# A change to a kernel

A Trainium2 kernel in Tile for eight cores. Each change is traced through the code before it is run; then its result is given, and at the end why.

## The inputs

From the reference program:

~~~python
D_MODEL = 1024
BATCH = 1
SEQ = 512
DEPTH = 2
HEAD_DIM = 64
N_SLOTS = 8
DILATED_GROUPS = ((128, 1), (512, 4), (2048, 16))
N_GROUPS = len(DILATED_GROUPS)
HALF_SPAN = 64
BLK = 64
ATT_WIDTH = N_SLOTS * HEAD_DIM
QKV_WIDTH = N_GROUPS * 3 * ATT_WIDTH
ALIBI_MAX = 8.0
POOL_WINDOWS = (2, 4, 8, 16)
POOL_GROUP = 128
POOL_WIDTH = len(POOL_WINDOWS) * POOL_GROUP
IN_WIDTH = QKV_WIDTH + POOL_WIDTH + 2 * D_MODEL
D_FF = -(-8 * D_MODEL // (3 * 256)) * 256
ALPHA = (2 * DEPTH) ** 0.25
BETA = (8 * DEPTH) ** -0.25
LN_EPS = 1e-5
N_MOD = 6
kernel_name = "hybrid_dilated_attn_pool_deepnorm_adaln"
_drawn_inputs = setup_float32
def setup_float32(seed: int = 0) -> dict:
    key = jax.random.key(0)
    ks = jax.random.split(key, 20)
    f32 = jnp.float32
    nrm = lambda k, shape, s: jax.random.normal(k, shape, f32) * s
    L = DEPTH
    return {
        "x": nrm(ks[0], (BATCH, SEQ, D_MODEL), 1.0),
        "c": nrm(ks[1], (BATCH, D_MODEL), 1.0),
        "w_ada": nrm(ks[2], (L, D_MODEL, N_MOD * D_MODEL), 0.2 * D_MODEL ** -0.5),
        "b_ada": nrm(ks[3], (L, N_MOD * D_MODEL), 0.01),
        "w_in": nrm(ks[4], (L, D_MODEL, IN_WIDTH), D_MODEL ** -0.5),
        "w_pool_mix": nrm(ks[5], (L, len(POOL_WINDOWS), POOL_GROUP, POOL_GROUP), POOL_GROUP ** -0.5),
        "pool_scale": 1.0 + nrm(ks[6], (L, POOL_WIDTH), 0.1),
        "w_att_out": nrm(ks[7], (L, ATT_WIDTH, D_MODEL), ATT_WIDTH ** -0.5),
        "w_pool_out": nrm(ks[8], (L, POOL_WIDTH, D_MODEL), POOL_WIDTH ** -0.5),
        "w_o": nrm(ks[9], (L, D_MODEL, D_MODEL), BETA * D_MODEL ** -0.5),
        "ln1_g": 1.0 + nrm(ks[10], (L, D_MODEL), 0.05),
        "ln1_b": nrm(ks[11], (L, D_MODEL), 0.02),
        "w_ffn_in": nrm(ks[12], (L, D_MODEL, 2 * D_FF), D_MODEL ** -0.5),
        "w_ffn_out": nrm(ks[13], (L, D_FF, D_MODEL), BETA * D_FF ** -0.5),
        "ln2_g": 1.0 + nrm(ks[14], (L, D_MODEL), 0.05),
        "ln2_b": nrm(ks[15], (L, D_MODEL), 0.02),
    }
def setup_float32(seed=0):
    import zlib
    import numpy as np
    out = dict(_drawn_inputs(seed))
    spreads = {}
    factors = {'b_ada': 6.908}
    for name, (base, spread) in spreads.items():
        noise = np.random.default_rng([zlib.crc32(name.encode()), seed]).standard_normal(out[name].shape)
        drawn = base * np.exp(spread * noise) if base else spread * noise
        out[name] = __import__('jax').numpy.asarray(drawn.astype(out[name].dtype))
    for name, factor in factors.items():
        out[name] = (out[name] * factor).astype(out[name].dtype)
    return out
def setup_inputs():
    return {k: jnp.asarray(v).astype(jnp.bfloat16) for k, v in setup_float32(0).items()}
~~~

## The kernel

This version passes the check below. Parts that the changes do not touch are left out, as marked.

~~~python
import contextlib
import itertools
import numpy as np
import ml_dtypes
import concourse.bass as bass
import concourse.tile as tile
from concourse import mybir
BF = mybir.dt.bfloat16
F32 = mybir.dt.float32
ALU = mybir.AluOpType
AF = mybir.ActivationFunctionType
AX = mybir.AxisListType
# ... lines 13 to 31 left out
def _tables():
# ... lines 33 to 61 left out
    for wi, w in enumerate(WINDOWS):
        big = np.zeros((512, 512), np.float64)
        for t in range(512):
            lo, hi = max(t - w // 2, 0), min(t + w // 2, 512)
# ... lines 66 to 75 left out
def kernel(tc, ins, outs):
# ... lines 77 to 83 left out
    eye_d = nc.inline_tensor(eye_np, name="eye")
    pid = nc.sync.partition_id()
    V, A, G, T = nc.vector, nc.scalar, nc.gpsimd, nc.tensor
    with contextlib.ExitStack() as stack:
# ... lines 88 to 91 left out
        rot = stack.enter_context(tc.sbuf_pool(name="rot", bufs=2))
        psp = stack.enter_context(tc.psum_pool(name="psp", bufs=8))
        def ps(name, shape=(128, 512), dt=F32):
            return psp.tile(list(shape), dt, name=name, tag="ps")
# ... lines 96 to 98 left out
        eye = cst.tile([128, 128], BF, name="eye")
        A.dma_start(out=eye[:], in_=eye_d[:, :])
        xin = act.tile([64, D], BF, name="xin")
        nc.sync.dma_start(out=xin[:], in_=ins["x"][0])
        def load_ada(l, ms):
            t = ada[l]
            for m in ms:
                nc.sync.dma_start(out=t[:, m * D : (m + 1) * D], in_=ins["w_ada"][l][:, m * D : (m + 1) * D])
# ... lines 107 to 118 left out
        QK = ((0, 0, 0), (64, 1, 0), (128, 0, 1), (192, 1, 1), (256, 2, 0), (320, 2, 1))
        def load_qk(l, which):
            v, qkv = w_in_view(l)
            if len(w_in) == l:
                w_in.append(wts.tile([128, 8, 896], BF, name=f"w_in{l}", tag="w_in"))
            t = w_in[l]
            for lo, g, j in which:
                nc.sync.dma_start(out=t[:, :, lo : lo + 64], in_=qkv[:, :, g, j, bass.ds(pid * 64, 64)])
# ... lines 127 to 158 left out
        def load_fi(l, i):
            if len(w_fi) == l:
                w_fi.append(wts.tile([128, 8, 2, 352], BF, name=f"w_fi{l}", tag="w_fi", bufs=1))
            v = ins["w_ffn_in"][l].rearrange("(k p) (a n) -> p k a n", p=128, a=2)
            for a in range(2):
                k = slice(4 * i, 4 * i + 4)
                nc.sync.dma_start(out=w_fi[l][:, k, a, :], in_=v[:, k, a, bass.ds(pid * 352, 352)])
        def load_fo(l):
            t = wts.tile([128, 3, D], BF, name=f"w_fo{l}", tag="w_fo", bufs=1)
            for i in range(3):
                n = 96 if i == 2 else 128
                nc.sync.dma_start(out=t[0:n, i, :], in_=ins["w_ffn_out"][l][128 * i : 128 * i + n])
            w_fo.append(t)
        ngate = [0]
        def dma_gate(src):
            t = cst.tile([1, 16], src.dtype, name=f"gate{ngate[0]}")
            ngate[0] += 1
            nc.sync.dma_start(out=t[:], in_=src)
# ... lines 177 to 204 left out
        A.activation(out=th[:], in_=ccol[:], func=AF.Tanh, scale=0.5)
        sc = cst.tile([128, 1], F32, name="sc")
        V.scalar_tensor_tensor(out=sc[:], in0=th[:], scalar=1.0, in1=ccol[:], op0=ALU.add, op1=ALU.mult)
        scb = cst.tile([128, 1], BF, name="scb")
        V.tensor_scalar(out=scb[:], in0=sc[:], scalar1=0.5, scalar2=None, op0=ALU.mult)
# ... lines 210 to 219 left out
        def mod_finish(l, lo, n, every):
            tot = cst.tile([128, 8 * n], F32, name=f"pmt{l}{lo}")
            V.tensor_reduce(out=tot[:], in_=every[:].rearrange("p r f -> p f r"), axis=AX.X, op=ALU.add)
            for m in range(lo, lo + n):
                one = 1.0 if m in (1, 2, 4, 5) else 0.0
                V.scalar_tensor_tensor(
                    out=mod[:, l, m, :], in0=tot[:, (m - lo) * 8 : (m - lo) * 8 + 8], scalar=one, in1=bada[:, l, m, :], op0=ALU.add, op1=ALU.add
                )
        kw = dict(skip_group_check=True)
        def warm(n):
            p = ps(f"warm{next(uid)}")
            for _ in range(n):
                T.matmul(p[:], eye[:], ones[:].unsqueeze(1).to_broadcast([128, 4, 128]), start=True, stop=True)
        class Exchange:
            def __init__(self, **dsts):
                self.dsts, self.names, self.inc = dsts, list(dsts), {}
                self.cm = tc.collective(replica_groups=GROUPS, shared_outs=[t[:] for t in dsts.values()], sems=len(dsts))
# ... lines 237 to 239 left out
            def send(self, name, src, **pattern):
                self.inc[name] = self.cc.remote_dma_broadcast_einops(self.dsts[name][:], src, remote_sem=self.sem(name), **pattern)
            def wait(self, name):
                self.cc.wait_inc(self.sem(name), self.inc.pop(name), acquire=[self.dsts[name][:]])
            def go(self, name, src, **pattern):
                self.send(name, src, **pattern)
# ... lines 246 to 249 left out
        def expand(name, col, tag, eng=G):
            t = cst.tile([128, 8, 32], BF, name=name, tag=tag, bufs=2)
            eng.tensor_copy(t[:], col.unsqueeze(2).to_broadcast([128, 8, 32]))
            return t
        class Prep:
            def __init__(self, name, i, g, b, s1=None, s0=None):
                self.i, self.double, self.name = i, s1 is not None, name
                if self.double:
                    gs = cst.tile([128, 8], F32, name=f"gs{i}")
                    G.tensor_tensor(out=gs[:], in0=g, in1=s1, op=ALU.mult)
                    self.ge = expand(f"ge{name}", gs[:], "ge")
                    G.tensor_copy(wcol[:, :, 0], gs[:])
                    G.tensor_tensor(out=wcol[:, :, 32], in0=bk[:, i, :], in1=s1, op=ALU.mult)
# ... lines 263 to 270 left out
            def rows(self):
                p = ps(f"rw_{self.name}", (128, 8, 128), BF)
                for k in range(8):
                    T.transpose(p[:, k, :], wcol[:, k, :], eye[:])
                t = self.rowst = cst.tile([128, 8, 128], BF, name=f"rows_{self.name}", tag="rowst", bufs=2)
                A.activation(out=t[:], in_=p[:], func=AF.Copy)
        class Boundary:
            def __init__(self, name, h, prep):
                self.name, self.h, self.p = name, h, prep
            def sums_pe(self, xres, rcv):
                yps = self.yps = ps(f"y_{self.name}", (128, 8, 32))
                T.matmul(yps[:], eye[:], xres[:], start=True, stop=False, **kw)
                for r in range(8):
                    T.matmul(yps[:], eye[:], rcv[:, r, :].rearrange("p (m t) -> p m t", m=8), start=False, stop=r == 7, **kw)
            def sums_act(self):
                self.y = rot.tile([128, 2, 8, 32], BF, name="ysq")
                A.activation(out=self.y[:, 0], in_=self.yps[:], func=AF.Copy)
                A.activation(out=self.y[:, 1], in_=self.yps[:], func=AF.Square)
            def sums_dve(self):
                self.yg = rot.tile([128, 8, 32], BF, name="yg")
                V.tensor_tensor(out=self.yg[:], in0=self.y[:, 0], in1=self.p.ge[:], op=ALU.mult)
# ... lines 292 to 295 left out
            def stats(self):
                y, sw = self.y, self.p.double and self.p.stat
                if self.p.double:
                    self.sb = ps(f"sb_{self.name}", (128, 3, 32))
                    for i in range(3):
                        for k in range(8):
                            T.matmul(self.sb[:, i, :], sw[:, i, k, :], y[:, 0, k, :], start=i + k == 0, stop=k == 7, **kw)
                st = self.st = ps(f"st_{self.name}", (128, 3, 32))
                for k in range(8):
                    T.matmul(st[:, 0:2, :], mean_w[:], y[:, :, k, :], start=k == 0, stop=k == 7, **kw)
                if self.p.double:
                    for k in range(8):
                        T.matmul(st[:, 2, :], sw[:, 3, k, :], y[:, 1, k, :], start=False, stop=k == 7, **kw)
            def small(self, n, dt=F32):
                return rot.tile([128, 32], dt, name=n)
            def chain_a(self, mid=None):
# ... lines 312 to 336 stand in the diff
                    mid()
                V.tensor_tensor(out=self.u[:], in0=sb[:, 1, :], in1=sq[:], op=ALU.mult)
                V.tensor_tensor(out=e1[:], in0=e1[:], in1=mp[:], op=ALU.subtract)
                V.tensor_tensor(out=self.u[:], in0=self.u[:], in1=e1[:], op=ALU.add)
            def chain_b(self):
                rb = self.rb = self.small("rb", BF)
                if self.p.double:
                    l2 = self.small("l2")
                    A.activation(out=l2[:], in_=self.u[:], func=AF.Ln)
                    self.r2 = self.small("r2", BF)
# ... lines 347 to 350 left out
                r = self.small("r")
# ... lines 352 to 354 left out
                V.scalar_tensor_tensor(out=mv[0:1, :], in0=self.st[0:1, 0, :], scalar=-1.0, in1=r[0:1, :], op0=ALU.mult, op1=ALU.mult)
                self.v = rot.tile([128, 8, 32], BF, name="v")
                V.tensor_tensor(out=self.v[:], in0=self.yg[:], in1=self.bc(self.rb), op=ALU.mult)
# ... lines 358 to 360 left out
            def bc(self, t):
                return t[:].unsqueeze(1).to_broadcast([128, 8, 32])
            def rows(self):
                q = self.q = ps(f"q_{self.name}", (128, 8, 32))
                for k in range(8):
                    T.matmul(q[:, k, :], self.p.rowst[:, k, :], mvs[self.h][:], start=True, stop=True)
            def output(self):
                q = self.q
                if not self.p.double:
                    o = rot.tile([128, 8, 32], BF, name="o")
                    V.tensor_tensor(out=o[:], in0=self.v[:], in1=q[:], op=ALU.add)
                    return o
                w = rot.tile([128, 8, 32], BF, name="w")
                V.tensor_tensor(out=w[:], in0=self.yg[:], in1=q[:], op=ALU.add)
                V.tensor_tensor(out=w[:], in0=w[:], in1=self.bc(self.r2), op=ALU.mult)
                h = rot.tile([128, 8, 32], BF, name="hown")
# ... lines 377 to 384 stand in the diff
                V.tensor_tensor(out=x[:], in0=cen[:], in1=self.p.ab[:], op=ALU.add)
                return x
        GATHER = dict(repeat="R p f -> S p R f")
        SCATTER = dict(rearrange="R p (S f) -> S p R f")
        def flat(t):
            return t[:].rearrange("p k t -> p (k t)")
        def h_tiles(name):
            return [act.tile([128, 8, 256], BF, name=f"hT{h}_{name}", tag=f"hT{h}", bufs=2) for h in range(2)]
        tx = ps("tx", (128, 8, 64), BF)
        for k in range(8):
            T.transpose(tx[:, k, :], xin[:, k * 128 : (k + 1) * 128], eye[0:64, 0:64])
        txv = tx[:].rearrange("p k (j f) -> p k f j", f=4)
        ey = act.tile([128, 8, 2, 64], BF, name="ey", tag="gts")
        A.activation(out=ey[:, :, 0, :].rearrange("p k (f j) -> p k f j", f=4), in_=txv, func=AF.Copy)
        A.preload_act_table_set(SET_LN)
        V.tensor_tensor(out=ey[:, :, 1, :], in0=ey[:, :, 0, :], in1=ey[:, :, 0, :], op=ALU.mult)
        pmm = mod_partial(0, 0, 2)
        dma_gate(pmm[0:1, 0:16])
        load_qk(0, QK[2:4])
        every0 = cst.tile([128, 8, 16], F32, name="every0")
        hT = h_tiles("l0")
        ex = Exchange(m=every0, h0=hT[0], h1=hT[1])
        ex.go("m", pmm[:], **GATHER)
        est = ps("est", (128, 2, 64))
        for k in range(8):
            T.matmul(est[:], mean_w[:], ey[:, k, :, :], start=k == 0, stop=k == 7)
        tA, tB = ps("tA", (128, 128), BF), ps("tB", (128, 128), BF)
        T.transpose(tA[:], rows[:, 0, :], eye[:])
        T.transpose(tB[:], rows[:, 1, :], eye[:])
        warm(12)
        emsq, ev, er = (cst.tile([128, 64], F32, name=n) for n in ("emsq", "ev", "er"))
        erb = cst.tile([128, 64], BF, name="erb")
        A.activation(out=emsq[:], in_=est[:, 0, :], func=AF.Square)
        V.scalar_tensor_tensor(out=ev[:], in0=est[:, 1, :], scalar=EPS, in1=emsq[:], op0=ALU.add, op1=ALU.subtract)
        A.activation(out=er[:], in_=ev[:], func=AF.Ln)
        A.activation(out=erb[:], in_=er[:], func=AF.Exp, scale=-0.5)
# ... lines 421 to 423 left out
        for h in range(2):
            t = slice(32 * h, 32 * h + 32)
            b832 = lambda a: a.unsqueeze(1).to_broadcast([128, 8, 32])
            ez = rot.tile([128, 8, 32], BF, name="w")
            V.tensor_tensor(out=ez[:], in0=ey[:, :, 0, t], in1=b832(est[:, 0, t]), op=ALU.subtract)
            if h == 0:
                mod_finish(0, 0, 2, every0)
            V.tensor_tensor(out=ez[:], in0=ez[:], in1=b832(erb[:, t]), op=ALU.mult)
            V.tensor_tensor(out=ez[:], in0=ez[:], in1=mod[:, 0, 1, :].unsqueeze(2).to_broadcast([128, 8, 32]), op=ALU.mult)
            hh = rot.tile([128, 8, 32], BF, name="hown")
            V.tensor_tensor(out=hh[:], in0=ez[:], in1=mod[:, 0, 0, :].unsqueeze(2).to_broadcast([128, 8, 32]), op=ALU.add)
            ex.send(f"h{h}", flat(hh), **GATHER)
        dma_gate(hh[0:1, 0, 0:16])
        load_qk(0, QK[4:6])
# ... lines 438 to 446 left out
        load_ada(0, (2, 3, 4, 5))
        load_mid(0, 1)
        for h in range(2):
            x = rot.tile([128, 8, 32], BF, name=f"xres{h}")
            V.tensor_scalar(out=x[:], in0=ey[:, :, 0, 32 * h : 32 * h + 32], scalar1=ALPHA, scalar2=None, op0=ALU.mult)
            xres.append(x)
        biasS = cst.tile([128, 1280], BF, name="biasS")
        biasT = cst.tile([128, 512], BF, name="biasT")
        def make_bias(i):
            for dst, src, n0 in (((biasS, tsd, 1024), (biasT, ttd, 256))[i],):
                for g, (a, b) in ((1, (n0, n0 + 128)), (2, (n0 + 128, n0 + 256)), (0, (0, n0))):
                    V.tensor_scalar(out=dst[:, a:b], in0=src[:, a:b], scalar1=slp[:, g : g + 1], scalar2=None, op0=ALU.mult)
        def gate_col(l, m):
            gc = cst.tile([128, 8], F32, name=f"gc{l}{m}")
            V.tensor_scalar(out=gc[:], in0=mod[:, l, m, :], scalar1=0.5, scalar2=None, op0=ALU.mult)
            return gc
        vo = [act.tile([128, 4, 128], BF, name=f"vo{g}") for g in range(3)]
# ... lines 464 to 471 left out
        V.tensor_tensor(out=prod[:, :, 2:5:2, :], in0=gb3, in1=gb3, op=ALU.mult)
        V.tensor_tensor(out=prod[:, :, 3, :], in0=gb3[:, :, 0, :], in1=gb3[:, :, 1, :], op=ALU.mult)
        psum5 = cst.tile([128, 15], F32, name="psum5")
        V.tensor_reduce(out=psum5[:], in_=prod[:].rearrange("p i j k -> p (i j) k"), axis=AX.X, op=ALU.add)
# ... lines 476 to 506 left out
        class Layer:
            def __init__(self, l):
                self.l = l
                self.kc = act.tile([64, 8, 4, 16], BF, name=f"kc{l}", tag="kc")
                self.vT0 = act.tile([128, 8, 4, 16], BF, name=f"vT0{l}", tag="vT0")
                self.vT1 = act.tile([128, 4, 8, 16], BF, name=f"vT1{l}", tag="vT1")
# ... lines 513 to 515 left out
            def inproj(self, h, b):
                self.evac(h, b, self.mm(h, b))
# ... lines 518 to 524 left out
            def evac(self, h, b, p):
# ... lines 526 to 533 left out
                elif b == 2:
                    A.activation(out=phase(qk2[0][64:128, 256 * h : 256 * h + 256]), in_=pv[0:64], func=AF.Copy)
                    V.tensor_copy(phase(qk2[1][64:128, 256 * h : 256 * h + 256]), pv[64:128])
                elif b == 3:
                    A.activation(out=self.vT0[:, :, f2, :], in_=pv, func=AF.Copy)
                elif b == 4:
                    A.activation(out=self.vT1[:, f2, :, :].rearrange("p e r j -> p r e j"), in_=pv, func=AF.Copy)
                else:
                    A.activation(out=self.gts[:, b - 5, 256 * h : 256 * h + 256], in_=p[:], func=AF.Tanh, scale=0.5)
            def maxima_b(self, half):
                q01, k01 = qk01
                q2, k2 = qk2
                if half == 0:
                    self.mx = rot.tile([128, 4], F32, name="mx")
                pB = ps(f"sB{self.l}{half}")
                for i in range(2):
                    n0, m0 = 16 + 128 * (2 * half + i), 128 * (2 * half + i)
                    T.matmul(pB[:, 256 * i : 256 * i + 128], q01[64:128, n0 : n0 + 128], k01[64:128, n0 : n0 + 128], start=True, stop=True)
                    T.matmul(pB[:, 256 * i + 128 : 256 * i + 256], q2[64:128, m0 : m0 + 128], k2[64:128, m0 : m0 + 128], start=True, stop=True)
                for i in range(2):
                    ph = 2 * half + i
                    junk = rot.tile([128, 256], BF, name="junk")
                    V.tensor_tensor_reduce(
                        out=junk[:], in0=pB[:, 256 * i : 256 * i + 256], in1=biasS[:, 1024:1280], scale=1.0,
                        scalar=-3e38, op0=ALU.add, op1=ALU.max, accum_out=self.mx[:, ph : ph + 1],
                    )
            def maxima_a(self, half):
                q01, k01 = qk01
                mx = self.mx
                pA = ps(f"sA{self.l}{half}")
                for i in range(2):
                    n0 = 16 + 128 * (2 * half + i)
                    for s in range(4):
                        T.matmul(
                            pA[32 * s : 32 * s + 32, 256 * i : 256 * i + 256],
                            q01[0:64, n0 + 32 * s : n0 + 32 * s + 32],
                            k01[0:64, 32 * s : 32 * s + 512].rearrange("d (p w) -> d p w", p=4)[:, :, 0:64],
                            start=True, stop=True,
                        )
                for i in range(2):
                    ph = 2 * half + i
                    junk = rot.tile([128, 256], BF, name="junk")
                    V.tensor_tensor_reduce(
                        out=junk[:], in0=pA[:, 256 * i : 256 * i + 256], in1=biasS[:, 256 * ph : 256 * ph + 256], scale=1.0,
                        scalar=mx[:, ph : ph + 1], op0=ALU.add, op1=ALU.max, accum_out=mx[:, ph : ph + 1],
                    )
                for i in range(2):
                    ph = 2 * half + i
                    V.tensor_scalar(
                        out=dms[ph][:, 16:144], in0=eye[:], scalar1=mx[:, ph : ph + 1], scalar2=-1.0, op0=ALU.mult, op1=ALU.mult
                    )
            def scores(self, half):
# ... lines 586 to 588 left out
                pA, pB = ps(f"tA{l}{half}"), ps(f"tB{l}{half}")
                phs = (2 * half, 2 * half + 1)
                for i, ph in enumerate(phs):
                    T.matmul(
                        pA[:, 256 * i : 256 * i + 256], eye[:], biasT[:, 64 * ph : 64 * ph + 64].unsqueeze(1).to_broadcast([128, 4, 64]),
                        start=i == 0, stop=False, **kw,
                    )
                T.matmul(
                    pB[:].rearrange("p (i n) -> p i n", i=2), eye[:], biasT[:, 256:512].unsqueeze(1).to_broadcast([128, 2, 256]),
                    start=True, stop=False, **kw,
                )
                for i, ph in enumerate(phs):
                    for c in range(4):
                        T.matmul(
                            pA[:, 256 * i + 64 * c : 256 * i + 64 * c + 64], ones[:], dms[ph][:, 32 * c : 32 * c + 64], start=False, stop=False, **kw
                        )
                    T.matmul(
# ... lines 606 to 608 left out
                for i, ph in enumerate(phs):
# ... lines 610 to 614 left out
                    for c in range(4):
                        T.matmul(
# ... lines 617 to 619 left out
                        if c % 2 == 0:
                            o, kx, qx = b[c // 2]
                            T.matmul(o, kx, qx, start=False, stop=True, **kw)
                self.pt = []
                for n, p in (("A", pA), ("B", pB)):
                    t = rot.tile([128, 512], BF, name=f"pt{n}")
# ... lines 626 to 645 stand in the diff
                for c in range(4):
                    v = (0, 1, 1, 2)[c]
                    T.matmul(pp[64:128, 128 * c : 128 * c + 128], u[:, c, :], poolm[:, 128 * v : 128 * v + 128], start=True, stop=True, **kw)
                    oc = pp[64:128, 128 * c : 128 * c + 128].rearrange("p (r f j) -> p r f j", r=2, f=4)
                    if c > 0:
                        T.matmul(oc[:, 0, :, 0:2], u[:, c - 1, :], poolm[:, 384:392], start=False, stop=True, **kw)
                    if c < 3:
                        T.matmul(oc[:, 1, :, 14:16], u[:, c + 1, :], poolm[:, 392:400], start=False, stop=True, **kw)
                A.activation(
                    out=self.ap[64:128].rearrange("p h r e j -> p h r (e j)"), in_=pp[64:128, :].rearrange("p (r h t) -> p h r t", r=8, h=2),
                    func=AF.Copy,
                )
            def values(self, half):
                l = self.l
                ptA, ptB = self.po[half]
                po, pz = ps(f"o{l}{half}", (128, 128)), ps(f"z{l}{half}", (128, 128))
                first = set()
                def mm(i, dst, lhs, cols, src):
                    key = (id(dst), i)
                    T.matmul(dst[64 * i : 64 * i + 64, cols], lhs, src, start=key not in first, stop=False, **kw)
                    first.add(key)
                for g in (1, 2):
                    for dst in (po, pz):
                        for i in range(2):
                            ph = 2 * half + i
                            lhs = vo[g][:, ph, 0:64] if dst is po else ones[:, 0:64]
                            mm(i, dst, lhs, slice(0, 128), ptB[:, 256 * i + 128 * (g - 1) : 256 * i + 128 * g])
                for c in range(4):
                    a, b = (16 if c == 0 else 0), (48 if c == 3 else 64)
                    for dst in (po, pz):
                        for i in range(2):
                            lhs = vo[0][:, c, 0:64] if dst is po else ones[:, 0:64]
                            mm(i, dst, lhs, slice(32 * c - 16 + a, 32 * c - 16 + b), ptA[:, 256 * i + 64 * c + a : 256 * i + 64 * c + b])
                rz = rot.tile([128, 128], F32, name="rz")
                V.reciprocal(rz[:], pz[:])
                for i in range(2):
                    s = slice(64 * i, 64 * i + 64)
                    V.tensor_tensor(
                        out=self.ap[0:64, half, :, i, :], in0=po[s, :].rearrange("p (r j) -> p r j", r=8),
                        in1=rz[s, :].rearrange("p (r j) -> p r j", r=8), op=ALU.mult,
                    )
            def pool_weights(self):
                l = self.l
                pmx = ps(f"pmx{l}", (128, 4, 128), BF)
                for g in range(4):
                    T.transpose(pmx[:, g, :], mix[l][:, g, :], eye[:])
                mixs = rot.tile([128, 4, 128], BF, name="mixs", bufs=1)
                V.tensor_tensor(
                    out=mixs[:], in0=pmx[:], in1=colB[:, 64 + 4 * l : 68 + 4 * l].unsqueeze(2).to_broadcast([128, 4, 128]), op=ALU.mult
                )
                self.mixs = mixs
            def pool_weights2(self):
                l = self.l
                for i in range(2):
                    p = ps(f"pw{l}{i}")
                    for r in range(4 * i, 4 * i + 4):
                        T.matmul(
                            p[64:128, 128 * (r % 4) : 128 * (r % 4) + 128], self.mixs[:, r // 2, 64 * (r % 2) : 64 * (r % 2) + 64],
                            wpo[l][:, r // 2, :], start=True, stop=True,
                        )
                    A.activation(out=wap[l][64:128, 4 * i : 4 * i + 4, :], in_=p[64:128, :].rearrange("p (r n) -> p r n", r=4), func=AF.Copy)
            def project(self, h, apR):
                l = self.l
                ya, yp = ps(f"ya{l}{h}", (128, 256)), ps(f"yp{l}{h}", (128, 256))
# ... lines 710 to 717 stand in the diff
                    )
                    uv.append(t)
# ... lines 720 to 746 stand in the diff
            return [act.tile([128, 8, 8, 32], BF, name=f"{name}{h}", tag=f"part{h}") for h in range(2)]
        def rcv_tiles(name):
            return [act.tile([128, 8, 256], BF, name=f"{name}{h}", tag=f"rcv{h}") for h in range(2)]
        def flat4(t):
            return t[:].rearrange("p s m t -> p (s m t)")
        def ffn_mm(l, h, i, a):
            n = 96 if i == 2 else 128
            hv = hT[h][:].rearrange("p r (k t) -> p r k t", k=8)
            p = ps(f"f{l}{h}{i}{a}", (128, 256))
            for k in range(8):
                T.matmul(p[0:n, :], w_fi[l][:, k, a, 128 * i : 128 * i + n], hv[:, :, k, :], start=k == 0, stop=k == 7)
            return p[0:n, :], n
        def ffn_a(pn):
            p, n = pn
            t = rot.tile([128, 256], BF, name="ft")
            A.activation(out=t[0:n, :], in_=p, func=AF.Tanh, scale=0.5)
            uu = rot.tile([128, 256], BF, name="fu")
            V.scalar_tensor_tensor(out=uu[0:n, :], in0=t[0:n, :], scalar=1.0, in1=p, op0=ALU.add, op1=ALU.mult)
            return uu
        def ffn_b(l, h, i, uu, pn, hid):
            p, n = pn
            hd = act.tile([128, 256], BF, name=f"hid{l}{h}{i}", tag=f"hid{h}{i}")
            V.tensor_tensor(out=hd[0:n, :], in0=uu[0:n, :], in1=p, op=ALU.mult)
            hid.append(hd)
        def ffn_tile(l, h, i, hid):
            uu = ffn_a(ffn_mm(l, h, i, 0))
            ffn_b(l, h, i, uu, ffn_mm(l, h, i, 1), hid)
        def ffn_terms(l, hid):
            def term(i):
                n = 96 if i == 2 else 128
                return (lambda m: w_fo[l][0:n, i, 128 * m : 128 * m + 128]), hid[i][0:n, :]
            return [term(i) for i in range(3)]
# ... lines 779 to 785 left out
        for l in range(L):
            lay = Layer(l)
            def open_a():
# ... lines 789 to 791 left out
                for h, t in enumerate(h_tiles(f"f{l}")):
# ... lines 793 to 797 left out
            if l == 0:
                lay.inproj(0, 0)
                ln_consts()
                make_stat(0)
                make_stat(1)
                for h, b in ((0, 1), (1, 0), (1, 1)):
                    lay.inproj(h, b)
                make_bias(0)
                lay.inproj(0, 2)
# ... lines 807 to 816 stand in the diff
                p01 = lay.mm(0, 1)
                pend.sums_pe(xres_old[1], ex.dsts["r1"])
                lay.evac(0, 1, p01)
                pend.sums_act()
                pend.sums_dve()
# ... lines 822 to 826 left out
                hh = pend.output()
                ex.send("h1", flat(hh), **GATHER)
                p04 = lay.mm(0, 4)
                lay.evac(0, 2, p02)
                lay.evac(0, 3, p03)
                A.preload_act_table_set(SET_EXP)
                lay.evac(0, 4, p04)
# ... lines 834 to 839 stand in the diff
                ex.wait("h1")
                ex.wait("m2")
                ex.close()
                mod_finish(1, 3, 3, ex.dsts["m2"])
                gcs = [gate_col(l, 2), gate_col(l, 5)]
                ex = open_a()
                make_stat(2)
                prep = Prep(f"1{l}", 2 * l, *bnds[2 * l], mod[:, l, 4, :], mod[:, l, 3, :])
                lay.inproj(1, 1)
# ... lines 849 to 875 stand in the diff
            ex.wait("ap0")
            wo_term = lambda m: w_o[l][:, 128 * m : 128 * m + 128]
            parts = part_tiles(f"pa{l}")
            if l == 0:
                ex.wait("m")
# ... lines 881 to 896 stand in the diff
            b0.sums_act()
            if l == 0:
                prep.rows()
                dma_gate(ex.dsts["r0"][0:1, 0, 0:16])
                load_fi(0, 1)
            b0.sums_dve()
            ex.wait("ap1")
            warm(1)
# ... lines 905 to 914 stand in the diff
            if l == 0:
                dma_gate(parts[1][0:1, 0, 6, 0:16])
# ... lines 917 to 922 stand in the diff
            hid = [[], []]
# ... lines 924 to 936 stand in the diff
            fo0 = partial_mm(f"fo{l}0", ffn_terms(l, hid[0]), 0, 2)
            b1.rows()
            hh = b1.output()
            ex.send("h1", flat(hh), **GATHER)
            partial_evac(fo0, parts[0], gcs[1])
            if l == 0:
                pmm = mod_partial(1, 0, 3)
                ex.send("m1", pmm[:], **GATHER)
                ex.wait("h1")
                ex.wait("m1")
                every1 = ex.dsts["m1"]
# ... lines 948 to 955 left out
                    tiles[f"h{h}"] = hN[h]
            else:
                fall = {}
                for h in range(2):
                    for i in range(2):
# ... lines 961 to 971 stand in the diff
                prep = Prep("20", 1, *bnds[1], mod[:, 1, 1, :], mod[:, 1, 0, :])
            else:
                prep = Prep("21", 3, lnv[:, 2, 1, :], lnv[:, 3, 1, :])
            uu = ffn_a(ffn_mm(l, 1, 0, 0))
            xres = [bds[0].residual()]
            ffn_b(l, 1, 0, uu, ffn_mm(l, 1, 0, 1), hid[1])
            prep.rows()
            uu = ffn_a(ffn_mm(l, 1, 1, 0))
            xres.append(bds[1].residual())
            ffn_b(l, 1, 1, uu, ffn_mm(l, 1, 1, 1), hid[1])
            ex.wait("r0")
# ... lines 983 to 988 stand in the diff
            bds[0].sums_act()
            uu = ffn_a(ffn_mm(l, 1, 2, 0))
            bds[0].sums_dve()
            A.preload_act_table_set(SET_LN)
            bds[0].stats()
            fb2 = ffn_mm(l, 1, 2, 1)
            last_hid = lambda: ffn_b(l, 1, 2, uu, fb2, hid[1])
# ... lines 996 to 1002 left out
            hh = bds[0].output()
            if l == 0:
                ex.send("h0", flat(hh), **GATHER)
            partial(f"fo{l}1", ffn_terms(l, hid[1]), parts[1], gcs[1])
            ex.send("r1", flat4(parts[1]), **SCATTER)
            xres_old = xres
            if l == 0:
                ex.wait("h0")
                ex.wait("r1")
                dma_gate(ex.dsts["r1"][0:1, 0, 0:16])
                load_mix(1)
# ... lines 1014 to 1020 stand in the diff
        ov = out[0].rearrange("(r j f) d -> j f r d", r=8, f=4)
        def finish(h, o):
            for i in range(2):
                fin = act.tile([32, 512], BF, name=f"fin{h}{i}", tag=f"hT{h}", bufs=2)
# ... lines 1025 to 1031 stand in the diff
                ex.send(f"o{h}{i}", fin[:], **GATHER)
        def store(h):
            for i in range(2):
                ex.wait(f"o{h}{i}")
                for e, eng in enumerate((nc.sync, nc.scalar)):
                    eng.dma_start(out=ov[:, 2 * h + e, :, 512 * i : 512 * i + 512], in_=fall[f"o{h}{i}"][16 * e : 16 * e + 16])
        finish(0, hh)
        warm(4)
        ex.wait("r1")
        bds[1].sums(xres_old[1], ex.dsts["r1"])
        store(0)
        warm(2)
        bds[1].stats()
        bds[1].chain()
# ... lines 1046 to 1052 stand in the diff
~~~

## The check

Each version is built for the chip and then run in the instruction-level simulator with its race detector on. The run must end, and the outputs must be finite and agree with the reference within bounds. A version can fail by a data race, a semaphore race, a deadlock, NaN or inf, wrong values, a read of memory that it has not written, or a refusal by the build. The simulator fills memory that was never written with NaN and refuses most reads of bytes that still belong to an earlier tile. Tile gives a tile its slot at its first write; tiles of one tag take their slots in the order in which the code first writes them, while other ready work may be reordered; a deadlock over slots is found when the kernel is built.

## Change 1, to the kernel above

~~~diff
--- before.py
+++ after.py
@@ -312,25 +312,27 @@
                 st, mv = self.st, mvs[self.h]
                 msq, v1 = self.small("msq"), self.small("v1")
                 l1 = self.l1 = self.small("l1")
-                A.activation(out=msq[:], in_=st[:, 0, :], func=AF.Square)
+                mb = self.mb = self.small("mb")
                 if not self.p.double:
+                    V.tensor_copy(mb[:], st[:, 0, :])
+                    V.tensor_tensor(out=msq[:], in0=mb[:], in1=mb[:], op=ALU.mult)
                     V.scalar_tensor_tensor(out=v1[:], in0=st[:, 1, :], scalar=EPS, in1=msq[:], op0=ALU.add, op1=ALU.subtract)
                     A.activation(out=l1[:], in_=v1[:], func=AF.Ln)
                     return
                 sb = self.sb
                 mp, c2, e1, sq = (self.small(n) for n in ("mp", "c2", "e1", "sq"))
                 self.u = self.small("u1")
-                self.mb = self.small("mb", BF)
                 V.tensor_copy(c2[:], sb[:, 0, :])
                 V.tensor_scalar(out=mv[64:65, :], in0=sb[64:65, 0, :], scalar1=-1.0, scalar2=None, op0=ALU.mult)
+                V.tensor_copy(mb[:], st[:, 0, :])
                 V.tensor_tensor(out=c2[:], in0=sb[:, 0, :], in1=c2[:], op=ALU.mult)
-                V.tensor_copy(self.mb[:], st[:, 0, :])
+                V.tensor_tensor(out=msq[:], in0=mb[:], in1=mb[:], op=ALU.mult)
+                V.tensor_tensor(out=mp[:], in0=sb[:, 2, :], in1=mb[:], op=ALU.mult)
                 V.scalar_tensor_tensor(out=v1[:], in0=st[:, 1, :], scalar=EPS, in1=msq[:], op0=ALU.add, op1=ALU.subtract)
                 A.activation(out=l1[:], in_=v1[:], func=AF.Ln)
                 A.activation(out=sq[:], in_=l1[:], func=AF.Exp, scale=0.5)
                 A.activation(out=mv[32:33, :], in_=l1[32:33, :], func=AF.Exp, scale=0.5)
                 V.tensor_scalar(out=mv[0:1, :], in0=st[0:1, 0, :], scalar1=-1.0, scalar2=None, op0=ALU.mult)
-                V.tensor_tensor(out=mp[:], in0=sb[:, 2, :], in1=self.mb[:], op=ALU.mult)
                 V.scalar_tensor_tensor(out=e1[:], in0=v1[:], scalar=self.p.c4, in1=st[:, 2, :], op0=ALU.mult, op1=ALU.add)
                 V.tensor_tensor(out=mp[:], in0=mp[:], in1=c2[:], op=ALU.add)
                 if mid is not None:
@@ -377,8 +379,10 @@
                 V.tensor_tensor(out=h[:], in0=w[:], in1=self.p.sh[:], op=ALU.add)
                 return h
             def residual(self):
+                mb = self.small("mbb", BF)
+                V.tensor_copy(mb[:], self.mb[:])
                 cen = rot.tile([128, 8, 32], BF, name="cen")
-                V.tensor_tensor(out=cen[:], in0=self.y[:, 0], in1=self.bc(self.mb), op=ALU.subtract)
+                V.tensor_tensor(out=cen[:], in0=self.y[:, 0], in1=self.bc(mb), op=ALU.subtract)
                 V.tensor_tensor(out=cen[:], in0=cen[:], in1=self.bc(self.rb), op=ALU.mult)
                 V.tensor_tensor(out=cen[:], in0=cen[:], in1=self.p.ag[:], op=ALU.mult)
                 x = rot.tile([128, 8, 32], BF, name=f"xres{self.h}")
@@ -626,20 +630,20 @@
                     A.activation(out=t[:], in_=p[:], func=AF.Exp, scale=0.125)
                     self.pt.append(t)
                 self.po[half] = self.pt
-            def transposes(self):
+            def transposes(self, i):
                 l = self.l
-                self.u = rot.tile([128, 4, 64], BF, name="u", bufs=1)
-                for i, src in enumerate((self.vT0, self.vT1)):
-                    tv = ps(f"tv{l}{i}", (128, 4, 128), BF)
-                    for c in range(4):
-                        t = src[:, 2 * c : 2 * c + 2] if i == 0 else src[:, c : c + 1]
-                        T.transpose(tv[:, c, :], t.rearrange("p a b j -> p (a b j)"), eye[:])
-                    if i == 0:
-                        A.activation(out=self.u[:], in_=tv[:, :, 64:128], func=AF.Copy)
-                        A.activation(out=vo[0][:, :, 0:64], in_=tv[:, :, 0:64], func=AF.Copy)
-                    else:
-                        A.activation(out=vo[1][:, :, 0:64], in_=tv[:, :, 0:64], func=AF.Copy)
-                        A.activation(out=vo[2][:, :, 0:64], in_=tv[:, :, 64:128], func=AF.Copy)
+                src = (self.vT0, self.vT1)[i]
+                tv = ps(f"tv{l}{i}", (128, 4, 128), BF)
+                for c in range(4):
+                    t = src[:, 2 * c : 2 * c + 2] if i == 0 else src[:, c : c + 1]
+                    T.transpose(tv[:, c, :], t.rearrange("p a b j -> p (a b j)"), eye[:])
+                if i == 0:
+                    self.u = rot.tile([128, 4, 64], BF, name="u", bufs=1)
+                    A.activation(out=self.u[:], in_=tv[:, :, 64:128], func=AF.Copy)
+                    A.activation(out=vo[0][:, :, 0:64], in_=tv[:, :, 0:64], func=AF.Copy)
+                else:
+                    A.activation(out=vo[1][:, :, 0:64], in_=tv[:, :, 0:64], func=AF.Copy)
+                    A.activation(out=vo[2][:, :, 0:64], in_=tv[:, :, 64:128], func=AF.Copy)
             def pooling(self):
                 pp = ps(f"pp{self.l}")
                 u = self.u
@@ -710,8 +714,10 @@
                 for r in range(8):
                     T.matmul(ya[:], wap[l][0:64, r, :], apR[0:64, r, :], start=r == 0, stop=r == 7)
                     T.matmul(yp[:], wap[l][64:128, r, :], apR[64:128, r, :], start=r == 0, stop=r == 7)
+                return ya, yp
+            def merge(self, h, y2):
                 uv = []
-                for a, y in enumerate((ya, yp)):
+                for a, y in enumerate(y2):
                     t = rot.tile([128, 256], BF, name=f"uv{a}")
                     V.scalar_tensor_tensor(
                         out=t[:], in0=self.gts[:, a, 256 * h : 256 * h + 256], scalar=1.0, in1=y[:], op0=ALU.add, op1=ALU.mult
@@ -720,27 +726,26 @@
                 merged = rot.tile([128, 256], BF, name="merged")
                 V.tensor_tensor(out=merged[:], in0=uv[0][:], in1=uv[1][:], op=ALU.add)
                 return merged
-        def partial_mm(name, terms, lo=0, hi=4):
+        BANKS = (((0, 1), "v"), ((2, 3), "a"), ((4, 5), "v"), ((6,), "a"), ((7,), "v"))
+        def partial_mm(name, terms, lo=0, hi=5):
             res = []
             for i in range(lo, hi):
                 p = ps(f"{name}{i}")
-                for j in range(2):
-                    m = 2 * i + j
+                for j, m in enumerate(BANKS[i][0]):
                     for n, (lhs, rhs) in enumerate(terms):
                         T.matmul(p[:, 256 * j : 256 * j + 256], lhs(m), rhs, start=n == 0, stop=n == len(terms) - 1)
                 res.append((i, p))
             return res
         def partial_evac(res, part, gc):
             for i, p in res:
-                for j in range(2):
-                    m = 2 * i + j
+                for j, m in enumerate(BANKS[i][0]):
                     dst = part[:, :, m, :]
                     src = p[:, 256 * j : 256 * j + 256].rearrange("p (s t) -> p s t", s=8)
-                    if i % 2 == 1:
+                    if BANKS[i][1] == "a":
                         A.activation(out=dst, in_=src, func=AF.Identity, scale=gc[:, m : m + 1])
                     else:
                         V.tensor_scalar(out=dst, in0=src, scalar1=gc[:, m : m + 1], scalar2=None, op0=ALU.mult)
-        def partial(name, terms, part, gc, lo=0, hi=4):
+        def partial(name, terms, part, gc, lo=0, hi=5):
             for i in range(lo, hi):
                 partial_evac(partial_mm(name, terms, i, i + 1), part, gc)
         def part_tiles(name):
@@ -807,10 +812,9 @@
                 lay.inproj(1, 2)
                 lay.maxima_b(0)
                 lay.maxima_a(0)
-                for b in (3, 4):
-                    lay.inproj(0, b)
-                    lay.inproj(1, b)
+                lay.inproj(0, 3)
                 make_bias(1)
+                lay.inproj(1, 3)
                 ex = open_a()
             else:
                 lay.inproj(0, 0)
@@ -834,6 +838,8 @@
                 pmm = mod_partial(1, 3, 3)
                 ex.send("m2", pmm[:], **GATHER)
                 lay.inproj(0, 5)
+                dma_gate(hh[0:1, 0, 0:16])
+                load_fi(1, 1)
                 xres.append(pend.residual())
                 lay.maxima_b(0)
                 lay.inproj(0, 6)
@@ -849,27 +855,31 @@
                 lay.inproj(1, 2)
                 lay.maxima_a(0)
                 lay.inproj(1, 3)
-                lay.inproj(1, 4)
-            lay.transposes()
+            lay.transposes(0)
             lay.scores(0)
+            if l == 0:
+                lay.inproj(0, 4)
+            lay.inproj(1, 4)
+            lay.transposes(1)
             lay.pooling()
             lay.pool_weights()
-            lay.inproj(0, 5) if l == 0 else lay.inproj(1, 0)
             lay.values(0)
             ex.send("ap0", lay.ap[:, 0].rearrange("p r e j -> p (r e j)"), **GATHER)
-            lay.maxima_b(1)
-            if l == 0:
+            dma_gate(lay.ap[0:1, 0, 0, 0, :])
+            if l == 0:
+                load_fi(0, 0)
+                lay.maxima_b(1)
+                lay.maxima_a(1)
+                lay.inproj(0, 5)
+                lay.inproj(0, 6)
+                lay.pool_weights2()
                 pmm = mod_partial(0, 2, 4)
                 ex.send("m", pmm[:], **GATHER)
+            else:
+                load_fo(1)
+                lay.inproj(1, 0)
+                lay.maxima_b(1)
                 lay.maxima_a(1)
-                lay.inproj(0, 6)
-                lay.pool_weights2()
-                dma_gate(lay.ap[0:1, 0, 0, 0, :])
-                load_fi(0, 0)
-            else:
-                lay.maxima_a(1)
-                dma_gate(lay.ap[0:1, 0, 0, 0, :])
-                load_fo(1)
                 lay.inproj(1, 5)
                 lay.pool_weights2()
                 prep.rows()
@@ -881,16 +891,16 @@
                 mod_finish(0, 2, 4, ex.dsts["m"])
                 gcs = [gate_col(l, 2), gate_col(l, 5)]
                 prep = Prep(f"1{l}", 2 * l, *bnds[2 * l], mod[:, l, 4, :], mod[:, l, 3, :])
-            mg = [lay.project(0, ex.dsts["ap0"])]
-            lay.inproj(1, 5 if l == 0 else 6)
+            mg = [lay.merge(0, lay.project(0, ex.dsts["ap0"]))]
+            lay.scores(1)
             partial(f"wo{l}0", [(wo_term, mg[0][:])], parts[0], gcs[0])
             ex.send("r0", flat4(parts[0]), **SCATTER)
-            lay.scores(1)
+            lay.inproj(1, 5 if l == 0 else 6)
+            lay.values(1)
+            ex.send("ap1", lay.ap[:, 1].rearrange("p r e j -> p (r e j)"), **GATHER)
             if l == 0:
                 lay.inproj(1, 6)
             A.preload_act_table_set(SET_LN)
-            lay.values(1)
-            ex.send("ap1", lay.ap[:, 1].rearrange("p r e j -> p (r e j)"), **GATHER)
             b0, b1 = bds = [Boundary(f"1{l}{h}", h, prep) for h in range(2)]
             ex.wait("r0")
             b0.sums_pe(xres[0], ex.dsts["r0"])
@@ -905,10 +915,11 @@
             b0.stats()
             b0.chain()
             A.preload_act_table_set(SET_EXP)
-            mg.append(lay.project(1, ex.dsts["ap1"]))
+            y2 = lay.project(1, ex.dsts["ap1"])
             b0.rows()
             hh = b0.output()
             ex.send("h0", flat(hh), **GATHER)
+            mg.append(lay.merge(1, y2))
             warm(3)
             partial(f"wo{l}1", [(wo_term, mg[1][:])], parts[1], gcs[0])
             ex.send("r1", flat4(parts[1]), **SCATTER)
@@ -917,6 +928,7 @@
                 load_fo(0)
                 ada.append(wts.tile([128, 6 * D], BF, name="ada1", tag="ada", bufs=1))
                 load_ada(1, range(3))
+                load_qk(1, QK)
             warm(4)
             ex.wait("h0")
             hT = [ex.dsts["h0"], ex.dsts["h1"]]
@@ -924,13 +936,13 @@
             ffn_tile(l, 0, 0, hid[0])
             ffn_tile(l, 0, 1, hid[0])
             ex.wait("r1")
+            uu = ffn_a(ffn_mm(l, 0, 2, 0))
             b1.sums_pe(xres[1], ex.dsts["r1"])
             b1.sums_act()
             b1.sums_dve()
-            uu = ffn_a(ffn_mm(l, 0, 2, 0))
             A.preload_act_table_set(SET_LN)
+            ffn_b(l, 0, 2, uu, ffn_mm(l, 0, 2, 1), hid[0])
             b1.stats()
-            ffn_b(l, 0, 2, uu, ffn_mm(l, 0, 2, 1), hid[0])
             b1.chain()
             A.preload_act_table_set(SET_EXP)
             parts = part_tiles(f"pf{l}")
@@ -961,11 +973,7 @@
                         pool, tag = ((wts, "w_in"), (cst, "stat"))[i]
                         fall[f"o{h}{i}"] = tiles[f"o{h}{i}"] = pool.tile([32, 8, 512], BF, name=f"fall{h}{i}", tag=tag, bufs=2)
             ex = Exchange(**tiles)
-            if l == 0:
-                dma_gate(hT[1][0:1, 0, 0:16])
-                load_ada(1, range(3, 6))
-                load_qk(1, QK)
-            partial(f"fo{l}0", ffn_terms(l, hid[0]), parts[0], gcs[1], 2, 4)
+            partial(f"fo{l}0", ffn_terms(l, hid[0]), parts[0], gcs[1], 2, 5)
             ex.send("r0", flat4(parts[0]), **SCATTER)
             if l == 0:
                 mod_finish(1, 0, 3, every1)
@@ -983,6 +991,7 @@
             if l == 0:
                 dma_gate(ex.dsts["r0"][0:1, 0, 0:16])
                 load_v(1)
+                load_ada(1, range(3, 6))
                 load_gates(1)
             bds = [Boundary(f"2{l}{h}", h, prep) for h in range(2)]
             bds[0].sums_pe(xres[0], ex.dsts["r0"])
@@ -1014,7 +1023,6 @@
                 load_mid(1, 0)
                 load_mid(1, 1)
                 load_fi(1, 0)
-                load_fi(1, 1)
                 hT = hN
                 xres = [bds[0].residual()]
                 pend = bds[1]
@@ -1025,7 +1033,7 @@
                 to = ps(f"to{h}{i}", (32, 512), BF)
                 for k in range(4):
                     T.transpose(to[:, 128 * k : 128 * k + 128], o[:, 4 * i + k, :], eye[:])
-                if i == 0:
+                if i == 1:
                     A.activation(out=fin[:], in_=to[:], func=AF.Copy)
                 else:
                     V.tensor_copy(fin[:], to[:])
@@ -1046,7 +1054,7 @@
         warm(3)
         bds[1].rows()
         hh = bds[1].output()
-        warm(2)
+        warm(1)
         finish(1, hh)
         store(1)
         ex.close()
~~~

### Trace

1. Hunks in order.
 - chain_a: `mb` becomes F32 in `rot` and is allocated on both paths. `msq` moves from ACT to VectorE, and `mp` comes earlier.
 - residual: a new BF tile `mbb`.
 - transposes takes `i`; `u` is allocated under i == 0.
 - project is split into project and merge, so `ya`, `yp` live longer.
 - partial_*: five PSUM banks, `BANKS`.
 - layer 0 start: block 4 moves behind scores(0).
 - layer 1 start: a gate on `hh`, then `load_fi(1, 1)`.
 - middle: inproj, maxima, gates and scores(1) are reordered.
 - FFN: ffn_a and ffn_b of tile 2 come earlier; merge(1) follows output.
 - loads: `load_qk(1, QK)` earlier, `load_ada(1, range(3, 6))` later, one gate removed.
 - finish: engines swapped; `warm(1)`.

2. chain_a legality. `V.tensor_copy(mb[:], st[:, 0, :])` has one PSUM input and writes SBUF. `msq` has both inputs in `mb`, all from partition 0. `mp` takes `sb[:, 2, :]` in PSUM and `mb` in SBUF. The Trainium skill says VectorE may take only one tensor input from PSUM; each of these takes at most one, and so does `v1` (`st` with `msq`). Values: `msq` is the mean squared in F32, as the ACT Square gave; `mp` now uses an unrounded mean. The row at 0 of `mv` still reads `st`. The early-return path writes `mb` before `msq` reads it.

3. Can the two slots of tag `mb` deadlock, since `self.mb` lives until residual? First writes in order:
 - 10h0 slot 0, 10h1 slot 1;
 - 20h0 slot 0, 20h1 slot 1;
 - 11h0 slot 0, 11h1 slot 1;
 - 21h0 slot 0, 21h1 slot 1.
 
 20h0 needs the residual of 10h0: `xres = [bds[0].residual()]` stands before `bds` is rebound. 20h1 runs in layer 1 after `xres.append(bds[1].residual())`. 11h0 needs 20h0's residual, done at the end of layer 0 by `xres = [bds[0].residual()]`. 11h1 needs `pend.residual()`, early in layer 1. The 21 tiles need the residuals of 11h0 and 11h1, which precede them. Every release is earlier in code. `mbb` is written and read inside one residual. The growth is 128 bytes for `mb` and 128 for `mbb` per partition over two slots; the total cannot be formed from the printed lines.

4. transposes. Call 0 reads `vT0`, written by inproj(0, 3) and inproj(1, 3) in layer 0. In layer 1 the writers are `lay.evac(0, 3, p03)` and `lay.inproj(1, 3)`. Call 1 reads `vT1`: layer 0 has inproj(0, 4) and inproj(1, 4) just before; layer 1 has `lay.evac(0, 4, p04)` and the common inproj(1, 4). pooling reads `self.u`, set in call 0. values(0) reads vo[0..2] after both calls. scores(0) needs `biasT`, and `make_bias(1)` stands ahead of it; its printed lines name no `vo`.

5. Is inproj(1, 0) of layer 1 now too late? In the earlier order it already stood after scores(0). Between its old and new places lie values(0), which reads `ptA`, `ptB`, `vo` and `ones`, the ap0 send, a gate on `ap` and load_fo(1). None reads q or k. The next reader, `lay.maxima_b(1)`, follows it. The evac lines for b = 0 are left out.

6. Gates feeding merge. merge(0) reads gts[:, 0:2, 0:256]: layer 0 writes it by inproj(0, 5) and (0, 6) before `ex.wait("ap0")`; layer 1 does so near its start. merge(1) reads columns 256 to 511: in layer 0 inproj(1, 5) follows `ex.send("r0"...)` and (1, 6) follows the ap1 send; in layer 1 inproj(1, 5) stands in the else branch and (1, 6) after r0. All precede merge(1).

7. PSUM slots. Tag `ps` has eight. From project(1) to merge(1) only `ya`, `yp` and the `q` of `b0.rows()` are live: `yps` was read by sums_act, `sb` and `st` by chain. After these three come the warm tile and five `wo` tiles. The release of `ya` is merge(1), ahead of them in code; its inputs `ap1` and `gts` are already produced, so nothing in merge waits on a later bank.

8. BANKS by hand. i = 0 gives m 0, 1; i = 1 gives 2, 3; i = 2 gives 4, 5; i = 3 gives 6; i = 4 gives 7. The `fo0` call with lo 0, hi 2 covers 0 to 3, and the call `2, 5` covers 4 to 7. The other calls use hi = 5. No column of `part` is missed. Each bank is read by one engine, VectorE or ACT, and the single-m banks read only columns 0:256, which were written. The gate on `parts[1][0:1, 0, 6, 0:16]` reads column m = 6, written by i = 3.

9. FFN. `uu` of tile 2 is made before sums_pe and consumed by ffn_b before stats, with tag `fu` two deep and no other `fu` between. `hid[0]` has three entries before `fo0`. Tanh runs ahead of `preload_act_table_set(SET_LN)`. In layer 0 inproj(1, 6) also stays ahead of its preload, and scores(1), which uses Exp, is ahead too. Table choice holds.

10. Weights.
 - `load_qk(1, QK)` creates `w_in1`. Even with a single slot, layer 0's inproj calls all stand earlier, so the slot is obtainable. `load_v(1)` follows it.
 - `load_ada(1, range(3, 6))` fills ada1 columns 3 to 5; `mod_partial(1, 0, 3)` reads 0 to 2, loaded earlier, and `mod_partial(1, 3, 3)` comes in layer 1.
 - `load_fi(1, 0)` stays at the end of layer 0 and appends `w_fi1`; `load_fi(1, 1)` then finds length 2 and fills k 4 to 7. The first reader, `ffn_tile(1, 0, 0)`, comes much later.
 - `load_fi(0, 0)` remains ahead of `load_fi(0, 1)`. `load_fo(1)` waits for layer 0's `fo01` matmuls, all earlier.

11. Could a sync-queue gate close a cycle? `dma_gate(hh[0:1, 0, 0:16])` waits on `pend.output()`, already traced, with no later input. The next `hown` tiles are allocated after it and merely wait for its read. The gate on `ap` waits on values(0). The removed gate on hT[1] only paced loads; the order of ada1's loads against their readers rests on dependencies Tile records itself. One gate is added and one dropped, so gate space is level.

12. Exchanges. Every named send keeps one wait: m follows ap0 and is waited for after it; r0, ap1, h0, r1 keep their sequence. Destinations are declared in the same Exchange objects. scores(1) ahead of the `wo0` partial touches `ptA`, `ptB` slot 1, with dms[2], dms[3] from maxima_a(1). finish only swaps engines over two separate `to` banks.

13. No fault was found. The riskiest new access is the F32 `mb` kept across boundaries in two slots, closed by `xres = [bds[0].residual()]` and its sibling preceding each reuse. Next is the late fill of `w_fi1`, closed by its place ahead of the first ffn_tile of layer 1. Remaining doubt is the unprinted space total and hidden lines. The forecast is that the version should pass.

Verdict before the run: it passes the check (chance of passing: 88 in 100).

### Result

The version passed the check.

## Why change 1 passed

A near version failed with a data race:

~~~text
concourse.bass_interp.WorkerRaceCondition: Worker process crashed during simulation: 1 (exit code 1), 2 (exit code 1), 3 (exit code 1), 4 (exit code 1), 5 (exit code 1), 6 (exit code 1), 7 (exit code 1), 8 (exit code 1)
Worker 1 raised bass_rust.RaceCondition: Multi-core race on hT1_l1_1281: prior op issued by core 0, current op issued by core 0 (detected on core 0)
READ(hT1_l1_1281) without proper synchronization with prior op WRITE(hT1_l1_1281) that updates collective_7_88 to 18, but this READ only waited on collective_7_88 >= 16. The current op is SDMA packets on HWDGE queue of SP (qSPDynamicHW) engines 0,1,2,3,4,5,6,7,8,9,10,11,12,13,14,15 (#71 on engine 0).
[cut]
~~~

From that version to this one:

~~~diff
--- before.py
+++ after.py
@@ -839,5 +839,5 @@
                 ex.send("m2", pmm[:], **GATHER)
                 lay.inproj(0, 5)
-                dma_gate(hT[1][0:1, 0, 0:16])
+                dma_gate(hh[0:1, 0, 0:16])
                 load_fi(1, 1)
                 xres.append(pend.residual())
~~~

The place most easily broken is the new gate in layer 1 ahead of `load_fi(1, 1)`. It reads `hh[0:1, 0, 0:16]`, this core's own `hown` tile, written by `pend.output()`, so Tile's ordinary dependency orders the DMA.

The near version differs in that one line: it read `hT[1][0:1, 0, 0:16]`. That buffer is filled by every core's `ex.send("h1", flat(hh), **GATHER)`, and `ex.wait("h1")` is traced only further down. The wait merely declares a count, and of this core's reads and writes of the buffers in its `acquire=` only those traced after it wait for that count. The gate stood before it, so nothing held it for the arrivals of that send.

The message agrees: a READ of `hT1_l1_1281` by an SP-queue DMA "only waited on collective_7_88 >= 16" while a WRITE takes the semaphore to 18. A push adds 2 per sender, so 16 is one full gather and 18 is the first increment beyond it. What gave the earlier 16 is not named. The deciding rule, that the read must follow the wait, comes from how the tools treat a declared wait and from the message; the code shows the order.

On a chip. No chip run of this version is shown, and a pass in the simulator leaves that open.

The trace in hindsight. The forecast was right. Step 11 decided it: the gate "waits on `pend.output()`, already traced", a local write. It asked only about a cycle and did not weigh the remote-write race that the near version shows.

Step 11 is right in "one gate is added and one dropped, so gate space is level". The gates on `hh` and `hT[1]` balance, and the one on `ap` only moves, so the count is right, and each of these gate tiles has the same size.

Steps 5 and 10 lean on left-out lines (evac for b = 0, `load_v`). The result settles the space total and the `mb` slot question of steps 3 and 13, for this build.

To carry over. When a DMA gate is added between a send and its wait, check that its source is the sender's local tile and not the exchange's destination, which is safe to read only after the wait that acquires it.
